# A change to a kernel

A Trainium2 kernel in raw Bass. Each change is traced through the code before it is run; then its result is given, and at the end why.

## The inputs

From the reference program:

~~~python
D_MODEL = 1024
BATCH = 1
SEQ = 128
DEPTH = 1
DEC_BATCH = 1
DEC_SEQ = 256
PAST_LEN = 128
GRID_W = 64
H_A = 8
DH_A = 64
D_A = H_A * DH_A
WIN_H_MAX = 8
WIN_W = 16
KEY_BLOCK_W = 2 * WIN_W
D_CONV = 512
CONV_W = 3
H_C = 4
DK_C = 128
DV_C = 128
D_CK = H_C * DK_C
D_CV = H_C * DV_C
CHUNK = 16
N_EXPERTS = 64
N_GROUPS = 8
EXPERTS_PER_GROUP = N_EXPERTS // N_GROUPS
TOPK_GROUPS = 4
TOP_K = 8
D_EXPERT = 256
D_SHARED = 256
ROUTED_SCALE = 2.5
N_MOD = 6
EPS = 1e-6
NEG_BIG = -1e30
LOG_FLOOR = 1e-30
SPLIT_SIZES = (D_A, D_A, D_A, D_CONV, D_CONV, D_CONV, D_CK, D_CK, D_CK, D_CV, D_CV, D_MODEL, D_MODEL, D_MODEL)
D_IN = 3 * D_A + 3 * D_CONV + 3 * D_CK + 2 * D_CV + 3 * D_MODEL
kernel_name = 'hybrid_diffusion_na_conv_hgrn2_moe_step'
~~~

The reference program's inputs, by name, type and shape:

~~~text
x_prompt: float32 [1, 128, 1024]
x_sample: float32 [1, 256, 1024]
cache_k: float32 [1, 1, 128, 8, 64]
cache_v: float32 [1, 1, 128, 8, 64]
state_hgrn: float32 [1, 1, 2, 4, 128, 128]
c: float32 [1, 1024]
c_ctx: float32 [1024]
norm1_g: float32 [1, 1024]
norm2_g: float32 [1, 1024]
w_ada: float32 [1, 1024, 6144]
b_ada: float32 [1, 6144]
w_in: float32 [1, 1024, 8704]
rpb: float32 [1, 8, 15, 31]
w_conv: float32 [1, 3, 512]
lb_fwd: float32 [1, 512]
lb_bwd: float32 [1, 512]
hgrn_norm_g: float32 [1, 512]
w_br_a: float32 [1, 512, 1024]
w_br_b: float32 [1, 512, 1024]
w_br_c: float32 [1, 512, 1024]
w_out: float32 [1, 1024, 1024]
w_router: float32 [1, 1024, 64]
b_router: float32 [1, 64]
w_gate: float32 [1, 64, 1024, 256]
w_up: float32 [1, 64, 1024, 256]
w_down: float32 [1, 64, 256, 1024]
w_sh_gate: float32 [1, 1024, 256]
w_sh_up: float32 [1, 1024, 256]
w_sh_down: float32 [1, 256, 1024]
final_norm_g: float32 [1024]
~~~

## The kernel

This version passes the check below. Parts that the changes do not touch are left out, as marked.

~~~python
from contextlib import ExitStack
import numpy as np
import concourse.bass as bass
from concourse import mybir
F32 = mybir.dt.float32
F32R = mybir.dt.float32r
I32 = mybir.dt.int32
U32 = mybir.dt.uint32
ALU = mybir.AluOpType
ACT = mybir.ActivationFunctionType
AX = mybir.AxisListType
P = 128
D = 1024
KD = D // P
NT = 3
T = NT * P
CTX = P
GRID_W = 64
NH, DH = 8, 64
HC = 4
WCH = 512
NE, TOPK, NG, TOPG = 64, 8, 8, 4
DE = 256
ROUTED_SCALE = 2.5
EPS = 1e-6
NEG_BIG = -1e30
LOG_FLOOR = 1e-30
LEVELS = (2, 4, 8, 16, 32, 64, 128)
LATE = ([("src", 1)] + [("br", i) for i in range(4)] + [("src", 2)] + [("br", i) for i in range(4, 8)])
LATE_LOW_AT = {4: [("src", 1), ("br", 0)], 5: [("br", 1)], 6: [("br", 2)], 7: [("br", 3)], 9: [("src", 2)],
               10: [("br", 4)], 12: [("br", 5)], 14: [("br", 6)], 16: [("br", 7)]}
CG = 32
HALF = P // 2
BIG0 = NE
RTAB = P
RPAD = RTAB + 8
UNITS_MAX = NE // 2 * 3
BODY = 12
PASSES = UNITS_MAX // BODY
BR_EARLY = 7
HO_BANK = (6, 4, 5)
SH_BANK = (4, 5, 0)
WS, XGS, AHEAD, GAHEAD = 4, 3, 4, 3
NOWHERE = 4096
TAIL_BANK = (0, 2, 6)
PT_BANK = (4, 6, 7)
K_ID, K_SEL, K_MASK, K_LEV, K_SCAN, K_TRI, K_ONE, K_R128, K_TOK, K_COL, K_T8, K_END, K_SUB = range(13)
K_W = [P, 2 * P, GRID_W, 7 * P, T, P, P, P, NT * 4, 2, NG * NG, 0, RTAB]
K_AT = [sum(K_W[:i]) for i in range(14)]
C_N1, C_N2, C_C, C_ADA, C_LB, C_CONV, C_HG = range(7)
C_W = [KD, KD, 2 * KD, 4 * KD, 2 * HC, 12, HC]
C_AT = [sum(C_W[:i]) for i in range(8)]
def shape_constants():
# ... lines 54 to 63 left out
    put(K_SCAN, np.tile((np.arange(T) % P != 0).astype(np.float32), (P, 1)))
# ... lines 65 to 68 left out
    put(K_R128, np.tile(p[None, :].astype(np.float32), (P, 1)))
# ... lines 70 to 74 left out
    put(K_SUB, np.tile(np.where(r < BIG0, r % 2 * HALF - 1, -1 - P * (r - BIG0))[None].astype(np.float32), (P, 1)))
    g = np.arange(NG)
    put(K_T8, np.tile((g[None, :] < g[:, None]).astype(np.float32).reshape(1, -1), (P, 1)))
    return k
IN_CHUNKS = ["v", "ic", "q", "k", "u", "gb", "gc", "qc", "zf", "zb", "oc"] + [f"g{n}" for n in range(6)]
TOK_CHUNKS = ("v", "ic")
ADA_IN = {name: 4 + n for n, name in enumerate(("qc", "zf", "zb", "oc", "g0", "g1", "g2", "g3"))}
ADA_PLACE = {c: n for n, c in enumerate((4, 5, 10, 11, 6, 7, 8, 9))}
EARLY = 4
STREAM = ([x for n, name in enumerate(IN_CHUNKS)
# ... lines 85 to 88 left out
SLOT_OF = {key: n for n, key in enumerate(STREAM)}
ISSUE = list(range(len(STREAM)))
# ... lines 91 to 93 left out
NSLOT = 3
SPLIT = ("q", "k", "u", "gb", "gc", "qc", "zf", "zb", "oc")
def projection_units():
    units = []
    for n in range(EARLY):
        units.append(("ada", n, 0))
    for c, name in enumerate(IN_CHUNKS):
        for j in range(NT if name in TOK_CHUNKS else 4):
            units.append((name, c, j))
            if j == 2 and name in ADA_IN:
                units.append(("ada", ADA_IN[name], 0))
    return units
UNITS = projection_units()
AFTER = {}
for _n, (_name, _c, _j) in enumerate(UNITS):
    AFTER[("ada", _c) if _name == "ada" else _name] = _n + 1
FOUR_BANKS = AFTER["zf"]
SPLIT_G = [n for n, (name, c, j) in enumerate(UNITS) if name[0] == "g" and name[1].isdigit()]
# ... lines 112 to 183 left out
SCHEDULE = schedule()
assert SLOT_OF["sh", 0] % NSLOT == 0
assert [x for x in SCHEDULE if x[0] == "values"][-1][1] == NH - 1
def trunk(nc, x, consts, cols, b_gate, w_ada, w_in, w_br, w_out, rpb, cache_k, cache_v, state, w_router, b_router,
          w_sh_gate, w_sh_up, w_sh_down, w_gate, w_up, w_down, final_g, y, new_k, new_v, new_state):
    ada_rows = nc.dram_tensor("ada_rows", (P // CG, 2, 8 * WCH), F32, kind="Internal").ap()
    gate_rows = nc.dram_tensor("gate_rows", (4 * D,), F32, kind="Internal").ap()
    n2_rows = nc.dram_tensor("n2_rows", (T, D), F32, kind="Internal").ap()
    y_parts = nc.dram_tensor("y_parts", (T * TOPK, D), F32, kind="Internal").ap()
    with ExitStack() as ctx:
        def sb(name, shape, dt=F32):
            return ctx.enter_context(nc.sbuf_tensor(name, shape, dt))
        def sem(name):
            return ctx.enter_context(nc.semaphore(name))
        PS = ctx.enter_context(nc.psum_tensor("PS", [P, 8, 512], F32))
        K = sb("K", [P, K_AT[K_END]])
        C = sb("C", [P, C_AT[7]])
# ... lines 201 to 206 left out
        def with_rounded(name, shape, n):
            with nc.sbuf_tensor(name + "_r", [P, n], F32R) as r:
                pass
            return sb(name, shape), r
        nT, nT_r = with_rounded("nT", [P, KD, T], KD * T)
        bigA, bigA_r = with_rounded("bigA", [P, NSLOT * 4096], NSLOT * 4096)
        bigB, bigB_r = with_rounded("bigB", [P, 24608], 24608)
        bigC, bigC_r = with_rounded("bigC", [P, 5760], KD * T + KD * P + 2 * T)
# ... lines 215 to 219 left out
        def cut(t, at, shape, names="abcd"):
            n = int(np.prod(shape))
            v = t[:, at:at + n]
            if len(shape) == 1:
                return v
            ax = names[:len(shape)]
            return v.rearrange("p (" + " ".join(ax) + ") -> p " + " ".join(ax), **dict(zip(ax[:-1], shape[:-1])))
        G = cut(bigB, 0, (24, T))
        X = cut(bigB, 0, (NT, D))
        XN = cut(bigB, 3072, (NT, D))
        ADA = bigB[:, 6144:8192]
        EARLY_W = [bigB[:, 9216:13312], bigB[:, 13312:17408], bigB[:, 17408:21504], bigD[:, 0:4096]]
        pair = sel[:, :, 0]
        NHI = cut(bigB_r, 0, (KD, T))
        NLO = cut(nT_r, 0, (KD, T))
        WHI = cut(bigB_r, 3072, (2, KD, 256))
        WLO = cut(bigA_r, 0, (NSLOT, KD, 512))
        NHI2 = cut(bigC_r, 0, (KD, T))
        GHI = [cut(bigC_r, 3072, (KD, P)), cut(bigB_r, 12288, (KD, P))]
        ICH = cut(bigB_r, 13824, (KD, WCH))
        CK = bigB[:, 8192:8704]
        CKO = bigB[:, 8704:9216]
        ATT = 9216
        Q = cut(bigB, ATT, (4, T))
        KT = cut(bigB, ATT + 1536, (4, T))
        V = cut(bigB, ATT + 3072, (NT, 512))
        E = cut(bigB, ATT, (2, 768))
        QX = bigB[:, ATT + 1536:ATT + 2304]
        KX = bigB[:, ATT + 2304:ATT + 3072]
        KH = cut(bigB, ATT, (4, HC, P))
        KHT = cut(bigB, ATT + 2048, (4, HC, P))
        ST2 = cut(bigB, ATT, (2, HC, P))
        XH = cut(bigB, ATT, (NT, D))
        T1 = OQ = bigB[:, ATT + 3072:ATT + 3584]
        FG = bigB[:, ATT + 3584:ATT + 4608]
        UU = cut(bigB, 13824, (4, T))
        AT_ = cut(bigB, 13824, (HC, NT, P))
        OCT = UU
        GB = cut(bigB, 15360, (4, T))
        GC = cut(bigB, 16896, (4, 388))
        ZP = cut(bigB, 18448, (4, 388))
        KEY = cut(bigB, 16896, (2, HC, T))
        QC = cut(bigB, 20000, (HC, T))
        Z = cut(bigB, 21536, (2, HC, T))
        ADA_T = [bigB[:, 7168:7680], bigB[:, 7680:8192]]
        BIAS = cut(bigC, 0, (2, 2, T))
        CV = bigC[:, 1536:2048]
        CKT = cut(bigC, 2048, (4, P))
        SB = cut(bigC, 2560, (3, T))
        PR = cut(bigC, 3712, (3, T))
        PT = cut(bigC, 4864, (3, 2 * P))
        PTC = bigC[:, 5632:5760]
        EB = Z[:, :, :, CTX:T]
        STC = cut(bigC, 2048, (2, HC, P))
        OS = [bigC[:, 3072 + 512 * m:3584 + 512 * m] for m in range(NT)]
        MODP = cut(bigC, 5632, (2, 4, 2 * KD))
        ST = cut(bigC, 4608, (2, HC, P))
        GBC = cut(bigC, 0, (2, 2, D))
        csil_flat = csil[:, :, :].rearrange("p k c -> p (k c)")
        GRC = cut(csil_flat, 0, (8, 16))
        BGC = csil_flat[:, 128:144]
        SRC_H = [None, cut(nT_r, 0, (4, T)), cut(nT_r, 4 * T, (4, T))]
        SRC_L = [None, cut(bigB_r, 15360, (4, T)), cut(bigB_r, 13824, (4, T))]
        BRH = [cut(bigB_r, 16896 + 1024 * i, (4, 2 * P)) for i in range(7)] + [cut(bigB_r, 15360, (4, 2 * P))]
        IC = cut(bigD, 0, (NT, 512))
        OG = cut(bigD, 1536, (HC, T))
        OA = cut(bigD, 3072, (4, T))
        WSLOT = [bigB[:, 0:6144], bigA[:, 6144:12288], bigA[:, 0:6144], bigB[:, 13824:19968]]
        GU_W = [w[:, 0:4096].rearrange("p (g k n) -> p g k n", g=2, k=KD) for w in WSLOT]
        DN_W = [w[:, 4096:6144].rearrange("p (k n) -> p k n", k=2) for w in WSLOT]
# ... lines 290 to 292 left out
        XG = [bigB[:, 19968:20992], bigB[:, 20992:22016], nT_flat[:, 0:D]]
        HID = cut(bigB, 8192, (2, DE))
        HT = cut(bigB, 8704, (2, 2, P))
        SHO = [bigC[:, 0:D], bigC[:, D:2 * D], nT_flat[:, 2 * D:3 * D]]
        XT = cut(bigB, 6144, (2, KD, P))
        YS = cut(bigB, 22016, (2, D))
        HS = cut(bigB, 24064, (2, DE))
        WR = cut(bigD, 0, (KD, NE))
        BR = bigD[:, 512:576]
        SG = cut(bigD, 576, (NT, NE))
        SE = cut(bigD, 768, (NT, NE))
        SM = cut(bigD, 960, (NT, NE))
        MK = cut(bigD, 1152, (NT, NE))
        WW = cut(bigD, 1344, (NT, NE))
        M8 = cut(bigD, 1536, (NT, NG, 8))
        CMP = cut(bigD, 1728, (NT, NG, NG))
        CM2 = cut(bigD, 1920, (NT, NG, NG))
        CNT, BIG, END, STA, EON, TMP = (bigD[:, 2112 + 64 * i:2176 + 64 * i] for i in range(6))
        NSM, NBG, STS, STB, RC = (bigD[:, 1536 + 64 * i:1600 + 64 * i] for i in range(5))
        RK = cut(bigD, 1856, (NT, NE))
        TE = cut(bigC, 4864, (7, P))
        TER = cut(bigD, 3808, (NT, P))
        TAB = cut(bigD_r, 2496, (NT, RPAD, 3))
        POSR = cut(bigC, 4864, (NT, RPAD))
        GS = cut(bigD, 4160, (NT, NG))
        GK = cut(bigD, 4184, (NT, NG))
        T8 = cut(bigD, 4208, (NT, 8))
        WSUM = bigD[:, 4232:4235]
        SUBC = bigD[:, 4280:4280 + RTAB]
        RHS = cut(bigD_r, 4408, (2, 2, NT, 4))
        OH = cut(bigC_r, 4096, (2, NT, P))
        WC = bigD[:, 4260:4260 + BODY]
        NCNT = bigD[:, 4272:4273]
        IDX = sb("IDX", [P, BODY, 2], I32)
        ROW = sb("ROW", [1, RTAB + 4], I32)
        YG = ([cut(bigA, i, (2, D)) for i in (0, 2048, 6144, 8192)]
              + [cut(bigB, i, (2, D)) for i in (0, 2048, 6144, 13824, 15872, 19968)]
              + [cut(nT_flat, D, (2, D)), cut(bigD, 0, (2, D))])
        OHT = cut(bigC, 0, (2, NT, P))
        ACC = bigC[:, D:2 * D]
        TOKF = small[:, 92:94]
        SHG = cut(bigA, 0, (KD, 2 * DE))
        SHD = cut(bigA, 4096, (2, D))
        YN = XH
# ... lines 337 to 339 left out
        in_x = sem("x_loaded")
        in_cache = sem("cache_then_shared_down_loaded")
        in_state = sem("state_loaded")
        in_bias = [sem("bias_loaded_0"), sem("bias_loaded_1")]
        bias_masked = sem("bias_masked")
        in_xh = sem("residual_loaded")
        out_done = sem("zeros_then_outputs_written")
# ... lines 347 to 411 left out
        act_order = sem("act_order")
        pool_order = sem("pool_order")
        rows_go = sem("row_transfer_may_start")
        added = sem("results_added_through")
        sh_loaded = sem("shared_weights_loaded")
        bg_loaded = sem("gate_bias_loaded")
        gr_ready = sem("gate_rows_ready")
# ... lines 419 to 447 left out
        sh_added = sem("shared_added")
        gu_loaded = [sem(f"gate_up_loaded_{i}") for i in range(WS)]
        dn_loaded = [sem(f"down_loaded_{i}") for i in range(WS)]
        oh_done = sem("one_hots")
# ... lines 452 to 458 left out
        hid_done = sem("hidden")
        ht_ready = sem("hidden_t")
        ht_done = sem("hidden_t_taken")
        dn_ready = sem("down_products")
        ys_done = sem("results_weighted")
        scat = sem("results_added")
        y_back = [sem(f"early_ada_then_parts_loaded_{m}") for m in range(4 * NT)]
        early_ada = y_back[0:EARLY]
        part_ready = sem("parts_summed")
# ... lines 468 to 470 left out
        def arrived(eng, key):
            n = SLOT_OF[key]
            eng.wait_ge(loaded[n % NSLOT], 16 * (n // NSLOT + 1))
        def slot(key):
            return ring[:, SLOT_OF[key] % NSLOT, :]
        def bank_of(n):
            return 4 + UNITS[n][2] if UNITS[n][0] == "v" else n % (4 if n >= FOUR_BANKS else 2)
        def br_bank(i):
            return (2, 3, 0, 1)[i % 4] if i < KD else (4, 5, 2, 3, 0, 1)[(i - KD) % 6]
        def late_part(key):
            kind, i = key
            if kind == "src":
                return (GB, OCT)[i - 1], SRC_H[i], SRC_L[i]
            cols = slice(i % 4 * 2 * P, (i % 4 + 1) * 2 * P)
            at = SLOT_OF["br", 1 + i // 4] % NSLOT * 4096
            whole, low = (t[:, at:at + 4096].rearrange("p (k n) -> p k n", k=4) for t in (bigA, bigA_r))
            return whole[:, :, cols], BRH[i], low[:, :, cols]
        def free_after(eng, key):
            src, i = key
            if src == "ada":
                eng.wait_ge(unit_ready, AFTER[("ada", i)])
            elif src == "in":
                eng.wait_ge(unit_ready, AFTER[IN_CHUNKS[i]])
            elif src == "br":
                eng.wait_ge(br_ready, KD * (i + 1))
            elif src == "out":
                eng.wait_ge(wo_ready, 2 * NT)
        def half_of(name, half):
            c = IN_CHUNKS.index(name)
            w = slot(("in", c)).rearrange("p (k n) -> p k n", k=KD)
            cols = slice(half * 256, (half + 1) * 256)
            return w[:, :, cols], WLO[:, SLOT_OF["in", c] % NSLOT, :, cols], 2 * SPLIT.index(name) + half
        def gate_unit(n):
            _, c, j = UNITS[n]
            w = slot(("in", c)).rearrange("p (k n) -> p k n", k=KD)
            cols = slice(j * P, (j + 1) * P)
            return w[:, :, cols], WLO[:, SLOT_OF["in", c] % NSLOT, :, cols], SPLIT_G.index(n)
        def unit_count(eng):
            eng.wait_ge(row_done, 1)
            return eng.value_load(ROW[0:1, RTAB:RTAB + 1], min_val=1, max_val=UNITS_MAX)
        @block.sync
        def _(sp):
            sp.dma_start(C[:], cols).then_inc(in_cols, 16)
            wi = w_in.rearrange("(p k) n -> p k n", k=KD)
            wa = w_ada.rearrange("(p k) n -> p k n", k=KD)
# ... lines 516 to 572 left out
            def number(r):
                return sp.value_load(ROW[0:1, bass.ds(r, 1)], min_val=0, max_val=NE - 1)
            def gate_up_of(r, q):
                e = number(r)
                flat = lambda a: a[bass.ds(e, 1)].rearrange("o p n -> p (o n)")
                sp.dma_start(WSLOT[q][:, 0:KD * DE], flat(wg)).then_inc(gu_loaded[q], 16)
                sp.dma_start(WSLOT[q][:, KD * DE:2 * KD * DE], flat(wu)).then_inc(gu_loaded[q], 16)
            def down_of(r, q):
                e = number(r)
                sp.dma_start(WSLOT[q][:, 2 * KD * DE:], wd[bass.ds(e, 1)].rearrange("o p n -> p (o n)")).then_inc(dn_loaded[q], 16)
            def columns(turn2, s):
                return [(turn2 + (BIG0 + s), s)] if s < 2 else [(turn2, 2), (turn2 + 1, 3)]
# ... lines 585 to 595 left out
            with sp.Fori(0, PASSES) as pas:
                with sp.If(pas * BODY + 4 <= units):
                    for p in range(BODY):
# ... lines 599 to 603 left out
                        with sp.If(i + 3 <= units):
                            sp.wait_ge(dn_ready, i)
                            for r, q in columns(pas * 8 + (p + 3) // 3 * 2, (p + 3) % 3):
                                down_of(r, q)
            sp.wait_ge(gu_ready, units)
            sp.wait_ge(sh_added, NT)
            sp.wait_ge(added, units)
            parts = y_parts.rearrange("(m p r) d -> m p r d", p=P, r=TOPK)
            for m in range(NT):
                for c in range(4):
# ... lines 614 to 621 left out
        def _(act):
            chain = [0]
            def link(ins):
                chain[0] += 1
                ins.then_inc(act_order, 1)
                act.wait_ge(act_order, chain[0])
            act.dma_start(X, x.rearrange("(m p) d -> p m d", p=P)).then_inc(in_x, 16)
            for ev in SCHEDULE:
# ... lines 630 to 642 left out
                elif st == "xt":
                    for k in range(4 * ev[1], 4 * ev[1] + 4):
                        act.wait_ge(xnt_ready, k + 1)
                        nc.scalar.activation(nT[:, k, :], PS[:, 2 + k % 4, 0:T], ACT.Copy).then_inc(xt_copied, 1)
                elif st == "unit":
                    n = ev[1]
# ... lines 649 to 656 left out
                    if name == "ada":
                        if c < EARLY:
                            out = ADA[:, c * WCH:(c + 1) * WCH]
                        else:
                            out = ADA_T[c % 2]
                            if c >= 6:
                                act.wait_ge(ada_out[c % 2], 64 * (c // 2 - 2))
                        nc.scalar.activation(out, ps, ACT.Copy).then_inc(unit_taken, 1)
                        continue
                    if name == "v":
# ... lines 667 to 669 left out
                    elif name == "q":
                        nc.scalar.activation(Q[:, j, 0:CTX], ps[:, 0:CTX], ACT.Copy, scale=DH ** -0.5)
                        act_out = Q[:, j, CTX:T].rearrange("p (r c) -> p r c", c=GRID_W)[:, :, ::-1]
                        src = ps[:, CTX:T].rearrange("p (r c) -> p r c", c=GRID_W)
                        nc.scalar.activation(act_out, src, ACT.Copy, scale=DH ** -0.5).then_inc(unit_taken, 1)
                        continue
                    else:
# ... lines 677 to 693 left out
                        else:
                            act_out = G[:, (c - 11) * 4 + j, :]
                    nc.scalar.activation(act_out, src, ACT.Copy).then_inc(unit_taken, 1)
                elif st == "ic_split":
                    arrived(act, ("in", 1))
                    act.wait_ge(unit_ready, 3)
                    nc.scalar.activation(ICH, slot(("in", 1)).rearrange("p (k n) -> p k n", k=KD), ACT.Copy).then_inc(nhi_done, 1)
                elif st == "n_high":
                    act.wait_ge(n_ready, KD)
                    nc.scalar.activation(NHI, nT[:, :, :], ACT.Copy).then_inc(nhi_done, 1)
                elif st == "n_move":
                    nc.scalar.activation(NHI2, NHI.bitcast(F32), ACT.Copy).then_inc(nmove_done, 1)
                elif st == "split_g":
                    n = ev[1]
# ... lines 708 to 802 left out
                elif st == "late_act":
                    b = ev[1]
                    if b == 0:
# ... lines 806 to 809 left out
                        for i in range(2):
                            cols = ada_rows[:, :, (4 + 2 * i) * WCH:(6 + 2 * i) * WCH].rearrange("g v (p k) -> p (g v) k", k=KD)
                            act.dma_start(MODP[:, i, :, :].rearrange("p g (v k) -> p (g v) k", v=2), cols).then_inc(ada_back, 16)
                        act.dma_start(XH, x.rearrange("(m p) d -> p m d", p=P)).then_inc(in_xh, 16)
                        act.dma_start(BGC, b_gate[0].rearrange("(p c) -> p c", c=16)).then_inc(bg_loaded, 16)
# ... lines 815 to 817 left out
                elif st == "late_high":
                    kind, i = ev[1:]
                    if kind == "src":
# ... lines 821 to 825 left out
                        whole, high, _ = late_part(ev[1:])
                        nc.scalar.activation(high, whole, ACT.Copy).then_inc(late_high, 1)
                    else:
                        arrived(act, ("br", 1 + i // 4))
# ... lines 830 to 834 left out
                        whole, high, _ = late_part(ev[1:])
                        nc.scalar.activation(high, whole, ACT.Copy).then_inc(late_high, 1)
                elif st == "gates_out":
                    act.wait_ge(gr_ready, 1)
# ... lines 839 to 852 left out
                elif st == "rows":
                    m = ev[1]
                    for hf in range(2):
                        act.wait_ge(n2t_ready, 2 * m + hf + 1)
                        dst = N2[:, m, :].rearrange("p (f k) -> p k f", k=KD)[:, 4 * hf:4 * hf + 4, :]
                        nc.scalar.activation(dst, PS[:, 2 + hf, :].rearrange("p (k f) -> p k f", k=4), ACT.Copy).then_inc(n2_rowed, 1)
                    act.wait_ge(n2_rowed, 2 * m + 2)
                    act.dma_start(n2_rows[m * P:(m + 1) * P, :], N2[:, m, :]).then_inc(n2_out, 16)
# ... lines 861 to 863 left out
                elif st == "table_t":
                    act.wait_ge(te_ready, 1)
                    nc.scalar.activation(TER[0:NE, :, :], PS[0:NE, 3, 0:T].rearrange("p (a t) -> p a t", a=3), ACT.Copy)
                    nc.scalar.activation(TE[0:NE, 0:4, :], PS[0:NE, 6, :].rearrange("p (a t) -> p a t", a=4), ACT.Copy)
                    nc.scalar.activation(TE[0:NE, 4:7, :], PS[0:NE, 7, 0:T].rearrange("p (a t) -> p a t", a=3), ACT.Copy).then_inc(te_taken, 1)
                elif st == "table":
                    act.wait_ge(pr_ready, 1)
                    nc.scalar.activation(TAB[:, :, 0:RTAB, 1], PS[:, 6, 0:T].rearrange("p (m r) -> p m r", m=NT), ACT.Copy).then_inc(rt_sig, 1)
                    nc.scalar.activation(TAB[:, :, 0:RTAB, 0], PS[:, 7, 0:T].rearrange("p (m r) -> p m r", m=NT), ACT.Copy).then_inc(rt_sig, 1)
                elif st == "sh_silu":
                    m = ev[1]
# ... lines 875 to 878 left out
                elif st == "sh_down":
                    m = ev[1]
                    act.wait_ge(sht_ready, m + 1)
                    nc.scalar.activation(HT[:, m % 2, :, :], PS[:, 3, 0:2 * P].rearrange("p (k t) -> p k t", k=2), ACT.Copy).then_inc(sht_taken, 1)
                    act.wait_ge(shd_ready, m + 1)
                    nc.scalar.activation(SHO[m].rearrange("p (a n) -> p a n", a=2), PS[:, 1:3, :], ACT.Copy).then_inc(sho_done, 1)
            def take_xt(r, b):
                act.wait_ge(xg_t, r + 1)
                nc.scalar.activation(XT[:, b, :, :].rearrange("p (a k) t -> p a (k t)", a=2), PS[:, 0:2, :], ACT.Copy).then_inc(xt_done, 1)
            def silu(r, b):
                act.wait_ge(gu_ready, r + 1)
                nc.scalar.activation(HS[:, b, :], PS[:, 2 + b, 0:DE], ACT.Silu).then_inc(silu_done, 1)
            units = unit_count(act)
            take_xt(0, 0)
            take_xt(1, 1)
            silu(0, 0)
            def step(i, p):
                act.wait_ge(gu_ready, i)
                with act.If(i + 2 <= units):
                    take_xt(i + 1, p % 2)
                act.wait_ge(ht_ready, i)
                nc.scalar.activation(HT[:, p % 2, :, :], PS[:, 5, 0:2 * P].rearrange("p (k t) -> p k t", k=2),
                                     ACT.Copy).then_inc(ht_done, 1)
                with act.If(i + 1 <= units):
                    act.wait_ge(hid_done, i)
                    silu(i, (1 + p) % 2)
# ... lines 905 to 916 left out
        def _(pool):
            chain = [0]
            def link(ins):
                chain[0] += 1
                ins.then_inc(pool_order, 1)
                pool.wait_ge(pool_order, chain[0])
# ... lines 923 to 927 left out
            for h in range(NH):
# ... lines 929 to 931 left out
                for qr in range(4):
                    src = bass.AP(rpb.tensor, h * 15 * 31 + (7 - qr) * 31 - 48, [[1, GRID_W], [31, 4], [1, GRID_W]])
                    o = 64 * (qr % 2)
                    pool.dma_start(BIAS[o:o + 64, b, qr // 2, 0:256].rearrange("p (r c) -> p r c", r=4), src)\
                        .then_inc(in_bias[b], 16)
                pool.wait_ge(in_bias[b], 64 * (h // 2 + 1))
                for t in range(2):
                    v = BIAS[:, b, t, 0:256].rearrange("p (r c) -> p r c", r=4)
# ... lines 940 to 943 left out
            def gather(u, p):
                pool.wait_ge(idx_done, u + 1)
                pool.sem_inc(rows_go, 1)
                pool.indirect_dma_start(XG[p % XGS], None, n2_rows,
                                        bass.IndirectOffsetOnAxis(ap=IDX[:, p % BODY, 0:1], axis=0),
                                        bounds_check=T - 1, oob_is_err=False).then_inc(gathered[p % XGS], 16)
            pool.wait_ge(br_ready, 3 * KD)
            link(nc.gpsimd.memset(bigB[:, 19968:22016], 0.0))
# ... lines 952 to 960 left out
            for m in range(NT):
                pool.wait_ge(sho_done, m + 1)
                link(nc.gpsimd.tensor_tensor(SHO[m], SHO[m], GBC[:, 1, min(m, 1), :], ALU.mult))
                nc.gpsimd.tensor_tensor(XH[:, m, :], XH[:, m, :], SHO[m], ALU.add).then_inc(sh_added, 1)
            pool.wait_ge(out_done, 96)
            pool.sem_inc(added, 2)
            units = unit_count(pool)
            def step(i, p):
                with pool.If(i + 1 + GAHEAD <= units):
                    pool.wait_ge(xg_t, i + 1)
                    gather(i + GAHEAD, 1 + p + GAHEAD)
                with pool.If(i + 2 <= units):
                    pool.wait_ge(ys_done, i + 1)
                    pool.sem_inc(rows_go, 1)
                    pool.indirect_dma_start(y_parts, bass.IndirectOffsetOnAxis(ap=IDX[:, p, 1:2], axis=0),
                                            YS[:, p % 2, :], None, bounds_check=T * TOPK - 1, oob_is_err=False).then_inc(scat, 16)
                    pool.wait_ge(scat, 16 * i)
                    pool.sem_inc(added, 1)
            with pool.Fori(0, PASSES) as pas:
                with pool.If(pas * BODY + 1 <= units):
# ... lines 981 to 985 left out
        def _(dve):
            chain = [0]
            def link(ins):
                chain[0] += 1
                ins.then_inc(dve_order, 1)
                dve.wait_ge(dve_order, chain[0])
            def rsqrt_fix(ms, root, r, t):
                link(nc.vector.reciprocal(r, root))
                link(nc.vector.tensor_tensor(t, r, r, ALU.mult))
                link(nc.vector.tensor_tensor(t, t, ms, ALU.mult))
                link(nc.vector.tensor_scalar(t, t, -0.5, 1.5, ALU.mult, ALU.add))
                link(nc.vector.tensor_tensor(r, r, t, ALU.mult))
            def one_hots(turn2, s, b):
                halves = [(0, P, BIG0 + s)] if s < 2 else [(0, HALF, 0), (HALF, P, 1)]
                for h, (lo, hi, at) in enumerate(halves):
                    place = POSR[:, :, bass.ds(turn2 + at, 1)].broadcast_to([P, NT, hi - lo])
                    slots = kc(K_R128)[:, lo:hi].unsqueeze(1).broadcast_to([P, NT, hi - lo])
                    nc.vector.tensor_tensor(OH[:, b, :, lo:hi], slots, place, ALU.is_equal)
                    ins = nc.vector.tensor_copy(RHS[:, b, h, :, 1:4],
                                                TAB[:, :, bass.ds(turn2 + at, 1), :].rearrange("p m o c -> p m (o c)").bitcast(F32))
                ins.then_inc(oh_done, 1)
            def take_index(u, p, s):
                dve.wait_ge(ix_ready, u + 1)
                for h, (lo, hi) in enumerate([(0, P)] if s < 2 else [(0, HALF), (HALF, P)]):
                    ix = PS[lo:hi, 4, 4 * h:4 * h + 4]
                    nc.vector.tensor_reduce(WC[lo:hi, p:p + 1], ix[:, 2:4], AX.X, ALU.add)
                    ins = nc.vector.tensor_scalar(IDX[lo:hi, p, :], ix[:, 0:2], float(NOWHERE), None, ALU.add)
                ins.then_inc(idx_done, 1)
# ... lines 1014 to 1027 left out
            def mod_columns(which, ks, norm, cnt, src):
                n = ks.stop - ks.start
                b = cc(C_ADA).rearrange("p (s k) -> p s k", s=4)
                for s in range(2):
                    link(nc.vector.tensor_tensor(modc[:, which + s, :, ks], src[:, s, :, ks],
                                                 b[:, which + s, ks].unsqueeze(1).broadcast_to([P, 2, n]), ALU.add))
                link(nc.vector.tensor_scalar(modc[:, which + 1, :, ks], modc[:, which + 1, :, ks], 1.0, None, ALU.add))
                nc.vector.tensor_tensor(modc[:, which + 1, :, ks], modc[:, which + 1, :, ks],
                                        norm[:, ks].unsqueeze(1).broadcast_to([P, 2, n]), ALU.mult).then_inc(mod_ready, 1)
                dve.wait_ge(mod_ready, cnt)
            def take_level(i):
                dve.wait_ge(lev_ready, i + 1)
                if i == 0:
                    dve.wait_ge(zeroed, 3)
                if i > 0:
                    dve.wait_ge(lev_taken, i)
                mask = levmask[:, i % 8, :] if i % 8 < 7 else ident.bitcast(U32)
                for hh in range(2):
                    ins = nc.vector.copy_predicated(AT_[:, 2 * (i // 8) + hh, :, :], mask.unsqueeze(1).broadcast_to([P, NT, P]),
                                                    PS[:, 6 + hh, 0:T].rearrange("p (m t) -> p m t", m=NT))
                ins.then_inc(lev_taken, 1)
            def late_lows(i):
                for key in LATE_LOW_AT.get(i, ()):
                    whole, high, low = late_part(key)
                    dve.wait_ge(late_high, LATE.index(key) + 1)
                    nc.vector.tensor_tensor(low, whole, high.bitcast(F32), ALU.subtract).then_inc(late_low, 1)
            lows = []
            def low_part():
                w, low, i = gate_unit(lows.pop(0))
                dve.wait_ge(ghi_done, i + 1)
                nc.vector.tensor_tensor(low, w, GHI[i % 2].bitcast(F32), ALU.subtract).then_inc(glo_done, 1)
            dve.sem_inc(hid_done, 1)
            dve.sem_inc(ys_done, 1)
            for ev in SCHEDULE:
                st = ev[0]
                if st == "norm1":
# ... lines 1064 to 1068 left out
                    for m in range(NT):
                        nc.vector.tensor_scalar(XN[:, m, :], X[:, m, :], small[:, 12 + m:13 + m], None, ALU.mult).then_inc(xn_ready, 1)
                elif st == "ic_split":
                    dve.wait_ge(nhi_done, 1)
                    nc.vector.tensor_tensor(WLO[:, SLOT_OF["in", 1] % NSLOT, :, :],
                                            slot(("in", 1)).rearrange("p (k n) -> p k n", k=KD),
                                            ICH.bitcast(F32), ALU.subtract).then_inc(nlo_done, 1)
                elif st == "n_low":
                    dve.wait_ge(nhi_done, 2)
# ... lines 1078 to 1169 left out
                elif st == "ops":
# ... lines 1171 to 1178 left out
                    if l < 7:
                        L = LEVELS[l]
# ... lines 1181 to 1421 left out
            def hidden(r, b):
                dve.wait_ge(silu_done, r + 1)
                nc.vector.tensor_tensor(HID[:, b, :], HS[:, b, :], PS[:, 2 + b, DE:2 * DE], ALU.mult).then_inc(hid_done, 1)
            one_hots(AHEAD // 3 * 2, AHEAD % 3, AHEAD % 2)
            take_index(AHEAD, AHEAD, AHEAD % 3)
            hidden(0, 0)
            units = unit_count(dve)
            def prepare(i, p):
                u = 1 + p + AHEAD
                one_hots(pas * 8 + u // 3 * 2, u % 3, u % 2)
                take_index(i + AHEAD, u % BODY, u % 3)
            def step(i, p):
                with dve.If(i + 1 <= units):
                    prepare(i, p)
                    dve.wait_ge(ht_ready, i)
                    hidden(i, (1 + p) % 2)
                nc.vector.tensor_copy(TOKF[:, p % 2:p % 2 + 1], IDX[:, p, 0:1])
                dve.wait_ge(dn_ready, i)
                dve.wait_ge(added, i)
                nc.vector.tensor_scalar(YS[:, p % 2, :].rearrange("p (a n) -> p a n", a=2), PS[:, 6:8, :],
                                        WC[:, p:p + 1], None, ALU.mult).then_inc(ys_done, 1)
            with dve.Fori(0, PASSES) as pas:
                with dve.If(pas * BODY + 1 <= units):
# ... lines 1445 to 1448 left out
            def rows_of(m, chunks):
                for n, c in enumerate(chunks):
                    i = 4 * m + c
                    dve.wait_ge(y_back[i], 32 if i < EARLY else 16)
                    if n == 0:
                        link(nc.vector.tensor_tensor(ACC, YG[i][:, 0, :], YG[i][:, 1, :], ALU.add))
                    else:
                        for r in range(2):
                            link(nc.vector.tensor_tensor(ACC, ACC, YG[i][:, r, :], ALU.add))
            def residual(m):
                dve.wait_ge(part_ready, m + 1)
                two = lambda a: a.rearrange("p (a n) -> p a n", a=2)
                link(nc.vector.tensor_tensor(two(ACC), PS[:, TAIL_BANK[m]:TAIL_BANK[m] + 2, :], two(ACC), ALU.add))
                link(nc.vector.tensor_tensor(ACC, ACC, GBC[:, 1, min(m, 1), :], ALU.mult))
                nc.vector.tensor_tensor(XH[:, m, :], XH[:, m, :], ACC, ALU.add).then_inc(h2_done, 1)
                dve.wait_ge(h2_done, m + 1)
            def final_norm(m):
                col = lambda i: small[:, i + m:i + m + 1]
                dve.wait_ge(ssq2, NT + m + 1)
                nc.vector.tensor_scalar(col(4), col(0), 1.0 / D, EPS, ALU.mult, ALU.add).then_inc(ms2, 1)
                dve.wait_ge(ms2, NT + m + 1)
                dve.wait_ge(root2, NT + m + 1)
                rsqrt_fix(col(4), col(8), col(12), col(24))
                nc.vector.scalar_tensor_tensor(YN[:, m, :], XH[:, m, :], col(12), FG, ALU.mult, ALU.mult).then_inc(fin_done, 1)
            dve.wait_ge(sh_added, NT)
            dve.wait_ge(ys_done, units + 1)
            for b in range(2):
# ... lines 1476 to 1488 left out
        def _(pe):
            mm = nc.tensor.matmul
            def product(out, lhs, rhs, n):
                for k in range(n):
                    last = mm(out, lhs(k), rhs(k), start=(k == 0), stop=(k == n - 1))
                return last
            def index(u, s, b):
                pe.wait_ge(oh_done, u + 1)
                if not isinstance(u, int) or u > 0:
                    pe.wait_ge(idx_done, u)
                halves = 1 if s < 2 else 2
                for m in range(NT):
                    last = mm(PS[:, 4, 0:4 * halves], OH[:, b, m, :], RHS[:, b, 0:halves, m, :], start=(m == 0), stop=(m == NT - 1))
                last.then_inc(ix_ready, 1)
            for ev in SCHEDULE:
# ... lines 1504 to 1506 left out
                elif st == "unit":
# ... lines 1508 to 1515 left out
                    if n == FOUR_BANKS:
                        pe.wait_ge(s_taken, 3 * NH)
                    bank = bank_of(n)
                    if name == "ada":
# ... lines 1520 to 1805 left out
                elif st == "sh_down":
# ... lines 1807 to 1822 left out
                    last.then_inc(shd_ready, 1)
            def transposes(turn, b):
                pe.wait_ge(gathered[b], 16 * turn)
                for k in range(KD):
                    last = nc.tensor.transpose(PS[:, k // 4, k % 4 * P:(k % 4 + 1) * P], XG[b][:, k:D:KD], ident)
                last.then_inc(xg_t, 1)
            def gate_up(u, turn, p, ks):
                b, s = p % 2, p % 3
                if 0 in ks:
                    pe.wait_ge(gu_loaded[s], 32 * turn)
                    if s == 2:
                        pe.wait_ge(gu_loaded[3], 32 * turn)
                    pe.wait_ge(xt_done, u + 1)
                for k in ks:
# ... lines 1837 to 1843 left out
                    last.then_inc(gu_ready, 1)
            def down(turn, p):
                b, s = p % 2, p % 3
                pe.wait_ge(dn_loaded[s], 16 * turn)
                if s == 2:
                    pe.wait_ge(dn_loaded[3], 16 * turn)
                for hf in range(2):
                    cols = slice(hf * 512, (hf + 1) * 512)
                    for k in range(2):
                        if s < 2:
                            last = mm(PS[:, 6 + hf, :], HT[:, b, k, :], DN_W[s][:, k, cols], start=(k == 0), stop=(k == 1))
                        else:
                            mm(PS[0:HALF, 6 + hf, :], HT[:, b, k, 0:HALF], DN_W[2][:, k, cols], start=(k == 0), stop=(k == 1))
                            last = mm(PS[HALF:P, 6 + hf, :], HT[:, b, k, HALF:P], DN_W[3][:, k, cols], start=(k == 0), stop=(k == 1))
                last.then_inc(dn_ready, 1)
            pe.wait_ge(sho_done, NT)
            transposes(1, 0)
# ... lines 1861 to 1865 left out
            def hidden_t(i, p):
                pe.wait_ge(hid_done, i + 1)
                for k in range(2):
                    last = nc.tensor.transpose(PS[:, 5, k * P:(k + 1) * P], HID[:, p % 2, k:DE:2], ident)
                last.then_inc(ht_ready, 1)
            def step(i, p):
                with pe.If(i + 1 <= units):
                    turn = pas * 4 + ((1 + p) // 3 + 1)
                    with pe.If(i + 2 <= units):
                        pe.wait_ge(xt_done, i + 1)
                        transposes(pas * (BODY // XGS) + ((2 + p) // XGS + 1), (2 + p) % XGS)
                    pe.wait_ge(hid_done, i)
                    gate_up(i, turn, 1 + p, range(0, 4))
                    hidden_t(i, p)
                    index(i + AHEAD, (1 + p + AHEAD) % 3, (1 + p + AHEAD) % 2)
                    gate_up(i, turn, 1 + p, range(4, KD))
                with pe.Else():
                    hidden_t(i, p)
                pe.wait_ge(ht_done, i)
                pe.wait_ge(ys_done, i)
                down(pas * 4 + (p // 3 + 1), p)
# ... lines 1887 to 1892 left out
            def loaded_rows(m, c, first, stop):
                i = 4 * m + c
                pe.wait_ge(y_back[i], 32 if i < EARLY else 16)
                for r in range(2):
                    for hf in range(2):
                        last = mm(PS[:, TAIL_BANK[m] + hf, :], ident, YG[i][:, r, hf * 512:(hf + 1) * 512],
                                  start=(first and r == 0), stop=(stop and r == 1))
                return last
            def kept_rows(m, first, stop):
                for b in range(2):
                    for hf in range(2):
                        last = mm(PS[:, TAIL_BANK[m] + hf, :], OHT[:, b, m, :], YS[:, b, hf * 512:(hf + 1) * 512],
                                  start=(first and b == 0), stop=(stop and b == 1))
                return last
            loaded_rows(0, 0, True, False)
            pe.wait_ge(oht_done, 1)
            kept_rows(0, False, True).then_inc(part_ready, 1)
            kept_rows(1, True, False)
            loaded_rows(1, 0, False, False)
            loaded_rows(1, 1, False, True).then_inc(part_ready, 1)
            kept_rows(2, True, False)
            loaded_rows(2, 0, False, False)
            loaded_rows(2, 1, False, True).then_inc(part_ready, 1)
_OUTS = [("y", (T, D)), ("new_k", (P, 512)), ("new_v", (P, 512)), ("new_state", (2, HC, P, P))]
def kernel(**inputs):
# ... lines 1918 to 1923 left out
    cols = np.concatenate(
        [pk(a["norm1_g"][0]), pk(a["norm2_g"][0]), pk(a["c_ctx"]), pk(a["c"][0])]
        + [pk(b_ada[i]) for i in (0, 1, 3, 4)]
        + [hp(a["lb_fwd"][0]), hp(a["lb_bwd"][0]), hp(a["w_conv"][0]), hp(a["hgrn_norm_g"][0])], 1)
# ... lines 1928 to 1930 left out
    arrays = {
# ... lines 1932 to 1934 left out
        "b_gate": np.tile(np.concatenate([b_ada[2], b_ada[5]])[None], (2, 1)),
# ... lines 1936 to 1955 left out
    args = [nc.dram_tensor(f"in_{k}", v.shape, mybir.dt.from_np(v.dtype), kind="ExternalInput").ap() for k, v in arrays.items()]
    outs = [nc.dram_tensor(f"out_{k}", shape, F32, kind="ExternalOutput").ap() for k, shape in _OUTS]
# ... lines 1958 to 1964 left out
~~~

## The check

Each version is built for the chip and then run in the instruction-level simulator with its race detector on. The run must end, and the outputs must be finite and agree with the reference within bounds. A version can fail by a data race, a semaphore race, a deadlock, NaN or inf, wrong values, a read of memory that it has not written, or a refusal by the build. The simulator fills memory that was never written with NaN and refuses most reads of bytes that still belong to an earlier tile. The race detector takes semaphore waits and drains, with what follows from them, as order. Queue order serves between TensorE's matmuls and transposes, except in the row-tile case below; on another engine it does not order a compute instruction's write after an earlier compute instruction's read, whatever the distance. It also counts as data races, when nothing orders them, two engines on one PSUM bank and 32-partition quadrant, reads included; two matmuls from different row tiles of one tiling mode into one bank and quadrant; and two Pool instructions in which different Q7 cores both read or both write the same 16 partitions, the cores being counted from each operand's start partition. A wait on an engine's compute instruction covers its earlier compute instructions. Most reads of SBUF or PSUM bytes last written under another tensor's name are refused, padding included.

## Change 1, to the kernel above

~~~diff
--- before.py
+++ after.py
@@ -293,6 +293,10 @@
         XG = [bigB[:, 19968:20992], bigB[:, 20992:22016], nT_flat[:, 0:D]]
         HID = cut(bigB, 8192, (2, DE))
         HT = cut(bigB, 8704, (2, 2, P))
+        HTH = cut(bigB_r, 8704, (2, 2, P))
+        HTL = cut(bigB_r, 12288, (2, 2, P))
+        DNH = cut(bigC_r, 0, (2, D))
+        DNL = [cut(bigB_r, 4096, (2, D)), cut(bigA_r, 10240, (2, D))]
         SHO = [bigC[:, 0:D], bigC[:, D:2 * D], nT_flat[:, 2 * D:3 * D]]
         XT = cut(bigB, 6144, (2, KD, P))
         YS = cut(bigB, 22016, (2, D))
@@ -340,7 +344,7 @@
         in_x = sem("x_loaded")
         in_cache = sem("cache_then_shared_down_loaded")
         in_state = sem("state_loaded")
-        in_bias = [sem("bias_loaded_0"), sem("bias_loaded_1")]
+        in_bias = [sem("bias_loaded_then_results_written_0"), sem("bias_loaded_then_results_written_1")]
         bias_masked = sem("bias_masked")
         in_xh = sem("residual_loaded")
         out_done = sem("zeros_then_outputs_written")
@@ -412,7 +416,7 @@
         act_order = sem("act_order")
         pool_order = sem("pool_order")
         rows_go = sem("row_transfer_may_start")
-        added = sem("results_added_through")
+        added = sem("all_results_written")
         sh_loaded = sem("shared_weights_loaded")
         bg_loaded = sem("gate_bias_loaded")
         gr_ready = sem("gate_rows_ready")
@@ -459,9 +463,11 @@
         hid_done = sem("hidden")
         ht_ready = sem("hidden_t")
         ht_done = sem("hidden_t_taken")
+        dn_high = sem("down_w_high_ready")
+        dn_low = sem("down_w_low_then_hidden_low_ready")
         dn_ready = sem("down_products")
         ys_done = sem("results_weighted")
-        scat = sem("results_added")
+        scat, scat0 = in_bias, 64 * (NH // 2)
         y_back = [sem(f"early_ada_then_parts_loaded_{m}") for m in range(4 * NT)]
         early_ada = y_back[0:EARLY]
         part_ready = sem("parts_summed")
@@ -607,7 +613,7 @@
                                 down_of(r, q)
             sp.wait_ge(gu_ready, units)
             sp.wait_ge(sh_added, NT)
-            sp.wait_ge(added, units)
+            sp.wait_ge(added, 1)
             parts = y_parts.rearrange("(m p r) d -> m p r d", p=P, r=TOPK)
             for m in range(NT):
                 for c in range(4):
@@ -892,12 +898,21 @@
             take_xt(0, 0)
             take_xt(1, 1)
             silu(0, 0)
+            def down_high(turn, i, s):
+                act.wait_ge(dn_loaded[s], 16 * turn)
+                if s == 0:
+                    act.wait_ge(sh_added, NT - 1)
+                else:
+                    act.wait_ge(dn_ready, i - 1)
+                nc.scalar.activation(DNH, DN_W[s], ACT.Copy).then_inc(dn_high, 1)
             def step(i, p):
                 act.wait_ge(gu_ready, i)
+                if p % 3 < 2:
+                    down_high(pas * 4 + (p // 3 + 1), i, p % 3)
                 with act.If(i + 2 <= units):
                     take_xt(i + 1, p % 2)
                 act.wait_ge(ht_ready, i)
-                nc.scalar.activation(HT[:, p % 2, :, :], PS[:, 5, 0:2 * P].rearrange("p (k t) -> p k t", k=2),
+                nc.scalar.activation((HTH if p % 3 < 2 else HT)[:, p % 2, :, :], PS[:, 5, 0:2 * P].rearrange("p (k t) -> p k t", k=2),
                                      ACT.Copy).then_inc(ht_done, 1)
                 with act.If(i + 1 <= units):
                     act.wait_ge(hid_done, i)
@@ -963,7 +978,6 @@
                 link(nc.gpsimd.tensor_tensor(SHO[m], SHO[m], GBC[:, 1, min(m, 1), :], ALU.mult))
                 nc.gpsimd.tensor_tensor(XH[:, m, :], XH[:, m, :], SHO[m], ALU.add).then_inc(sh_added, 1)
             pool.wait_ge(out_done, 96)
-            pool.sem_inc(added, 2)
             units = unit_count(pool)
             def step(i, p):
                 with pool.If(i + 1 + GAHEAD <= units):
@@ -973,8 +987,11 @@
                     pool.wait_ge(ys_done, i + 1)
                     pool.sem_inc(rows_go, 1)
                     pool.indirect_dma_start(y_parts, bass.IndirectOffsetOnAxis(ap=IDX[:, p, 1:2], axis=0),
-                                            YS[:, p % 2, :], None, bounds_check=T * TOPK - 1, oob_is_err=False).then_inc(scat, 16)
-                    pool.wait_ge(scat, 16 * i)
+                                            YS[:, p % 2, :], None, bounds_check=T * TOPK - 1,
+                                            oob_is_err=False).then_inc(scat[p % 2], 16)
+                with pool.Else():
+                    pool.wait_ge(scat[p % 2], pas * (16 * BODY // 2) + (scat0 + 16 * (p // 2)))
+                    pool.wait_ge(scat[1 - p % 2], pas * (16 * BODY // 2) + (scat0 + 16 * ((p + 1) // 2)))
                     pool.sem_inc(added, 1)
             with pool.Fori(0, PASSES) as pas:
                 with pool.If(pas * BODY + 1 <= units):
@@ -1426,18 +1443,30 @@
             take_index(AHEAD, AHEAD, AHEAD % 3)
             hidden(0, 0)
             units = unit_count(dve)
-            def prepare(i, p):
+            def down_low(p):
+                if p % 3 < 2:
+                    dve.wait_ge(dn_high, pas * (BODY // 3 * 2) + (p // 3 * 2 + p % 3 + 1))
+                    nc.vector.tensor_tensor(DNL[p % 3], DN_W[p % 3], DNH.bitcast(F32), ALU.subtract).then_inc(dn_low, 1)
+            def hidden_low(i, p):
+                if p % 3 < 2:
+                    dve.wait_ge(ht_done, i)
+                    nc.vector.tensor_tensor(HTL[:, p % 2, :, :], PS[:, 5, 0:2 * P].rearrange("p (k t) -> p k t", k=2),
+                                            HTH[:, p % 2, :, :].bitcast(F32), ALU.subtract).then_inc(dn_low, 1)
+            def step(i, p):
                 u = 1 + p + AHEAD
-                one_hots(pas * 8 + u // 3 * 2, u % 3, u % 2)
-                take_index(i + AHEAD, u % BODY, u % 3)
-            def step(i, p):
                 with dve.If(i + 1 <= units):
-                    prepare(i, p)
+                    one_hots(pas * 8 + u // 3 * 2, u % 3, u % 2)
+                    down_low(p)
+                    take_index(i + AHEAD, u % BODY, u % 3)
+                    hidden_low(i, p)
                     dve.wait_ge(ht_ready, i)
                     hidden(i, (1 + p) % 2)
+                with dve.Else():
+                    down_low(p)
+                    hidden_low(i, p)
                 nc.vector.tensor_copy(TOKF[:, p % 2:p % 2 + 1], IDX[:, p, 0:1])
                 dve.wait_ge(dn_ready, i)
-                dve.wait_ge(added, i)
+                dve.wait_ge(scat[p % 2], pas * (16 * BODY // 2) + (scat0 + 16 * (p // 2)))
                 nc.vector.tensor_scalar(YS[:, p % 2, :].rearrange("p (a n) -> p a n", a=2), PS[:, 6:8, :],
                                         WC[:, p:p + 1], None, ALU.mult).then_inc(ys_done, 1)
             with dve.Fori(0, PASSES) as pas:
@@ -1844,17 +1873,23 @@
                     last.then_inc(gu_ready, 1)
             def down(turn, p):
                 b, s = p % 2, p % 3
-                pe.wait_ge(dn_loaded[s], 16 * turn)
-                if s == 2:
-                    pe.wait_ge(dn_loaded[3], 16 * turn)
+                if s < 2:
+                    pe.wait_ge(dn_low, pas * (BODY // 3 * 4) + 2 * (p // 3 * 2 + p % 3 + 1))
+                    for hf in range(2):
+                        cols, out = slice(hf * 512, (hf + 1) * 512), PS[:, 6 + hf, :]
+                        for k in range(2):
+                            mm(out, HTH[:, b, k, :], DNH[:, k, cols], start=(k == 0), stop=False)
+                            mm(out, HTL[:, b, k, :], DNH[:, k, cols], start=False, stop=False)
+                            last = mm(out, HTH[:, b, k, :], DNL[s][:, k, cols], start=False, stop=(k == 1))
+                    last.then_inc(dn_ready, 1)
+                    return
+                pe.wait_ge(dn_loaded[2], 16 * turn)
+                pe.wait_ge(dn_loaded[3], 16 * turn)
                 for hf in range(2):
                     cols = slice(hf * 512, (hf + 1) * 512)
                     for k in range(2):
-                        if s < 2:
-                            last = mm(PS[:, 6 + hf, :], HT[:, b, k, :], DN_W[s][:, k, cols], start=(k == 0), stop=(k == 1))
-                        else:
-                            mm(PS[0:HALF, 6 + hf, :], HT[:, b, k, 0:HALF], DN_W[2][:, k, cols], start=(k == 0), stop=(k == 1))
-                            last = mm(PS[HALF:P, 6 + hf, :], HT[:, b, k, HALF:P], DN_W[3][:, k, cols], start=(k == 0), stop=(k == 1))
+                        mm(PS[0:HALF, 6 + hf, :], HT[:, b, k, 0:HALF], DN_W[2][:, k, cols], start=(k == 0), stop=(k == 1))
+                        last = mm(PS[HALF:P, 6 + hf, :], HT[:, b, k, HALF:P], DN_W[3][:, k, cols], start=(k == 0), stop=(k == 1))
                 last.then_inc(dn_ready, 1)
             pe.wait_ge(sho_done, NT)
             transposes(1, 0)
~~~

### Trace

1. The hunks, in order.
- Buffers: HTH is bigB_r 8704..9216 and HTL is bigB_r 12288..12800. DNH is bigC_r 0..2048. DNL is bigB_r 4096..6144 and bigA_r 10240..12288.
- Names: `in_bias` and `added` get new names. `dn_high` and `dn_low` are new. `scat` becomes the two `in_bias` semaphores, with base 256.
- SP waits `added` for 1 instead of `units`.
- ACT: `down_high` rounds DN_W to DNH for slots 0 and 1, and the hidden transpose goes to HTH there.
- Pool: `sem_inc(added, 2)` and the wait after each scatter go. An Else waits on both scatter semaphores and increments `added`.
- DVE: `down_low` and `hidden_low` are added, and the YS wait moves to `scat[p % 2]`.
- PE: `down` becomes three products for s < 2, and s = 2 is unchanged.

2. Do the new buffers hit live data? HTL ends at 12800, where FG begins, and starts where XH ends (9216 + 3072 = 12288). DNH covers SHO[0] and SHO[1]. `GBC[:, 1]` starts at 2048 and OH at 4096, both outside it. Pool is the last reader of SHO[0..1], and `act.wait_ge(sh_added, NT - 1)` waits for 2, which is the add of m = 1. T1/OQ shares HTL's bytes; its users are in left-out lines, so no claim is made there. The visible spans close.

3. DNL[0] is the same bytes as DN_W[0] (WSLOT[0] columns 4096..6144), and DNL[1] is those of DN_W[1]. Each subtraction is element on element, two-source, with identical patterns. ACT has finished reading by `dn_high`. SP refills a slot's `DN_W` only after `dn_ready`, which follows PE's `dn_low` wait. Names agree: DMA writes bigB or bigA before DN_W is read, and DVE writes the `_r` name before PE reads DNL. This closes.

4. Is DNH overwritten too soon? Unit 1 (i = 2) waits `dn_ready` for 1, so `down` of unit 0 is over. Unit 3 (i = 4, s = 0) has `gu_ready` at 4. That increment is in PE step 3, after `down` in step 2, and a wait covers the earlier PE instructions. DVE's read of DNH precedes the `dn_low` that PE waited for. This closes.

5. Bank 5: PE transposes, ACT copies to HTH, DVE waits `ht_done` for i and then reads. The next `hidden_t` waits `hid_done` for i + 2. That count comes from 1 initial, 1 for `hidden(0)` and one per step, so it needs `hidden(i)`, which follows `hidden_low(i)`. No two engines meet on the bank. DVE's subtraction takes one PSUM input and one SBUF input, which the Trainium skill's PSUM page allows.

6. Counts of the new semaphores. `dn_high`: p = 0, 1, 3, 4 wait 1, 2, 3, 4, and a pass gives 8 = BODY // 3 * 2. `dn_low`: p = 0, 1, 3 wait 2, 4, 6, and a pass gives 16 = BODY // 3 * 4. Both match the increments.

7. Could ACT, DVE and PE wait in a ring? In step i ACT's `down_high` needs at most `dn_ready` i − 1, from PE step i − 1. That needs only `ht_done` and `dn_low` of step i − 1. DVE issues `one_hots` before `down_low`, so PE's `index` is not held by the weights. `take_index` then waits for that index. No ring is found here.

8. The products: HTH·DNH + HTL·DNH + HTH·DNL, with start only at k = 0 of each bank. Banks 6 and 7 are separate, so one start clears nothing of the other. The values are sound.

9. The scatter counts on DVE. Bias loading leaves each semaphore at 64 × 4 = 256, waited for by Pool at h = 6 and 7. DVE at p = 0 and 1 waits 256, and at p = 2 it waits 272, the scatter of unit 0. At pass 1, p = 0 it waits 256 + 96, six scatters of that parity. Only one scatter per semaphore is in flight, since the next of that parity follows DVE's wait. This closes.

10. Scatters of unit p − 1 and unit p may now be in flight together into `y_parts`. Do their rows meet? The rows are per token and rank, and padding goes to NOWHERE = 4096, above 3071. The bytes should be disjoint. How the detector regards indirect rows is not shown, so a small doubt stays.

11. Pool's Else is the branch of `If(i + 2 <= units)`. Unit p has i = p + 1 (within pass 0), so scatters happen for i = 1 .. units − 2, that is for units 0 .. units − 3. Take units = 5: scatters 0, 1, 2 leave scat[0] at 256 + 32 and scat[1] at 256 + 16.
 - i = 4, p = 3: the Else waits scat[1] for 256 + 16 and scat[0] for 256 + 16·2. Both are met, and `added` becomes 1.
 - i = 5, p = 4: it waits scat[0] for 256 + 32, which is met. It then waits scat[1] for 256 + 16·((4 + 1) // 2) = 256 + 32. That counts unit 3, whose rows are kept in YS and never scattered.

12. Does Pool run step i = units? The inner guard (lines 981 to 985) is left out. The printed outer guard is `pool.If(pas * BODY + 1 <= units)`, which admits i = units at p = 0. It is the same form as DVE's, whose step must run at i = units. SP's guard is tailored to its own step (`+ 4` with `i + 3`), but Pool's is not tailored to `i + 2`. A per-step guard of i <= units, or none, gives the second Else. Only a guard of i + 1 <= units would avoid it in general. No hunk alters these lines.

13. Would anything later free that wait? Only Pool's scatters increment `scat` after the bias loads, and Pool is the one waiting. SP proceeds on `added` 1 and the other engines finish, but Pool never ends. In the old code step i = units did nothing on Pool, so this wait is new.

14. Weighing: the split arithmetic, buffers and banks close. The concurrent scatters are a minor risk. The leading fault is the Else branch at the last unit, which waits for a scatter of unit units − 2 that never happens. It is certain if the left-out guard admits i = units, as the outer one suggests. The forecast is a hang, with a pass left open by the unseen guard.

Verdict before the run: it deadlocks (chance of passing: 36 in 100).

### Result

The version deadlocked.

~~~text
DeadlockException: Deadlock detected!
simulate(): machine quiescent with 5 timeline(s) still parked — deadlock:
  Core 0: PL waits for an instruction of its own.
  The program has branches, so an instruction said to be still to come may never run.
  Core 0: PL is stuck at I-2593 (EventSemaphore): bias_loaded_then_results_written_0 (Sem108) is 560 and must be >= 576. PL I-2461 (DMACopy, kernel.py:989) adds 16 on each pass of its loop, and PL is stuck in that loop at I-2593; 5 more instructions would add to it.
  Core 0: DVE is stuck at I-9180 (EventSemaphore, just after kernel.py:1501): barrier_Pool_Activation_PE_DVE_SP_release (Sem97) is 0 and must be >= 1. PL I-9185 (EventSemaphore) would add 4, but comes 163 instructions after I-2593, where PL is stuck.
  Core 0: SP is stuck at I-9182 (EventSemaphore): barrier_Pool_Activation_PE_DVE_SP_release (Sem97) is 0 and must be >= 1. PL I-9185 (EventSemaphore) would add 4, but comes 163 instructions after I-2593, where PL is stuck.
  Core 0: ACT is stuck at I-9176 (EventSemaphore, just after kernel.py:930): barrier_Pool_Activation_PE_DVE_SP_release (Sem97) is 0 and must be >= 1. PL I-9185 (EventSemaphore) would add 4, but comes 163 instructions after I-2593, where PL is stuck.
  Core 0: PE is stuck at I-9178 (EventSemaphore, just after kernel.py:1933): barrier_Pool_Activation_PE_DVE_SP_release (Sem97) is 0 and must be >= 1. PL I-9185 (EventSemaphore) would add 4, but comes 163 instructions after I-2593, where PL is stuck.
~~~

## Trying a fix

Step 11 found this. Sem108 is `scat[0]`: 560 is 256 + 16 * 19, while 576 is Pool's second Else wait with `pas` = 3, `p` = 3, so i = units = 40. Only i = units - 1 may run these waits; a guard there supplies that.

~~~diff
--- before.py
+++ after.py
@@ -991,7 +991,8 @@
                                             oob_is_err=False).then_inc(scat[p % 2], 16)
                 with pool.Else():
-                    pool.wait_ge(scat[p % 2], pas * (16 * BODY // 2) + (scat0 + 16 * (p // 2)))
-                    pool.wait_ge(scat[1 - p % 2], pas * (16 * BODY // 2) + (scat0 + 16 * ((p + 1) // 2)))
-                    pool.sem_inc(added, 1)
+                    with pool.If(i + 1 <= units):
+                        pool.wait_ge(scat[p % 2], pas * (16 * BODY // 2) + (scat0 + 16 * (p // 2)))
+                        pool.wait_ge(scat[1 - p % 2], pas * (16 * BODY // 2) + (scat0 + 16 * ((p + 1) // 2)))
+                        pool.sem_inc(added, 1)
             with pool.Fori(0, PASSES) as pas:
                 with pool.If(pas * BODY + 1 <= units):
~~~

With 40 units, only i = 39 (`pas` = 3, `p` = 2) now enters: it waits 560 on each semaphore, which the 38 scatters supply, and raises `added` once for SP. At i = 40 Pool waits for nothing. The branch inside an Else is a small build risk, and the final comparison of values was hidden by the hang. The other engines had reached the end barrier, so another ordering fault is unlikely. Chance of passing: 90 in 100.

The patched version passed the check.

The run confirms the guard: Pool ends, and the values and orders pass; it was not run on a chip. The patch cures the fault and gives up none of the change. "Only i = units - 1 may run these waits" is too strong: at i = units the first wait, `scat[p % 2]`, can be met; only the second cannot. The left-out lines were not guessed at, and no other printed place shows the slip.

## Why change 1 failed

The deciding rule comes from the code and the message: a wait above the sum of all increments never ends. Before the change Pool waited `scat` for `16 * i` only inside the branch that had just issued scatter i, and `sem_inc(added, 2)` stood for the two units that are never scattered. A chip would hang too (not run); the Trainium skill's page "Debugging Trainium Hangs" names unsatisfiable semaphore waits as a cause.

The trace in hindsight. The forecast was right. Step 11 decided it, and its example with units = 5 recounts correctly; the run shows the same pattern with the parities exchanged.

Step 13's "the other engines finish" holds only for their work before the end barrier: the message has SP, ACT, PE and DVE parked there, at a barrier that Pool would release, five timelines in all. Its conclusion that Pool never ends stands. Step 7's "needs only" is too narrow: PE step i − 1 also waits `hid_done` and `ys_done` before its `down`. Its finding of no ring stands, since the patched version keeps these waits and passed.

Step 12 rested on the left-out inner guard; the counts in the message settle that i = units reaches the Else. Step 2 left the T1/OQ users open; the patched version keeps the buffers and passed. Step 10's doubt about two scatters in flight concerns code that the patched version also keeps.

To carry over. When a wait per transfer is replaced by a final wait in an Else branch, list every trip that takes the branch and compare each target with the transfers really issued, the last trip above all. Where two trips take it, check what each covers before letting the consumer go on the first.
